# Moving the Z operand sum of the Winograd panels from the vector engine to an accumulating DMA on the gpsimd queue, with its own semaphore

A Trainium2 kernel in raw Bass, reviewed for correctness before it was run.

## The reference

~~~python
import jax, jax.numpy as jnp
from jax import lax
import numpy as np
D_MODEL = 2048
BATCH = 1
SEQ = 256
DEPTH = 1
CHUNK = 64
HEAD_DIM = 64
A_Q_HEADS = D_MODEL // 2 // HEAD_DIM
A_KV_HEADS = A_Q_HEADS // 8
A_GROUP = A_Q_HEADS // A_KV_HEADS
A_WINDOW = 128
A_WINDOW_CHUNKS = A_WINDOW // CHUNK
B_HEADS = D_MODEL // 2 // HEAD_DIM
B_LEFT_CHUNKS = 8
B_REL_CLIP = 256
T5_BUCKETS = 32
T5_MAX_DIST = 128
D_FF = -(-8 * D_MODEL // (3 * 256)) * 256
A_QW = A_Q_HEADS * HEAD_DIM
A_KVW = A_KV_HEADS * HEAD_DIM
B_W = B_HEADS * HEAD_DIM
IN_COLS = A_QW + 2 * A_KVW + 3 * B_W + 2 * D_MODEL
EPS = 1e-6
NEG = -1e30
kernel_name = 'hybrid_swa_sink_chunk_relbias_block'
def rms_norm(x, g):
    xf = x.astype(jnp.float32)
    y = xf * lax.rsqrt(jnp.mean(xf * xf, axis=-1, keepdims=True) + EPS)
    return (y * g.astype(jnp.float32)).astype(x.dtype)
def chunk_band(t, n_left):
    nc = t.shape[1]
    pad = [(0, 0)] * t.ndim
    pad[1] = (n_left, 0)
    tp = jnp.pad(t, pad)
    return jnp.concatenate([tp[:, s:s + nc] for s in range(n_left + 1)], axis=2)
def band_valid(n_chunks, n_left):
    c = jnp.arange(n_chunks)[:, None]
    j = jnp.arange((n_left + 1) * CHUNK)[None, :]
    return (c - n_left) * CHUNK + j >= 0
def band_rel(n_left):
    i = np.arange(CHUNK)[:, None]
    j = np.arange((n_left + 1) * CHUNK)[None, :]
    return j - n_left * CHUNK - i
def t5_bucket(rel):
    nb = T5_BUCKETS // 2
    max_exact = nb // 2
    ret = (rel > 0).astype(np.int32) * nb
    n = np.abs(rel)
    large = max_exact + (np.log(np.maximum(n, 1) / max_exact) / np.log(T5_MAX_DIST / max_exact) * (nb - max_exact)).astype(np.int32)
    large = np.minimum(large, nb - 1)
    return (ret + np.where(n < max_exact, n, large)).astype(np.int32)
def mixer_a(q, k, v, q_g, k_g, sink, t5_bias):
    b, s, _ = q.shape
    nc = s // CHUNK
    n_left = A_WINDOW_CHUNKS - 1
    q = rms_norm(q.reshape(b, s, A_Q_HEADS, HEAD_DIM), q_g).reshape(b, nc, CHUNK, A_KV_HEADS, A_GROUP, HEAD_DIM)
    k = rms_norm(k.reshape(b, s, A_KV_HEADS, HEAD_DIM), k_g).reshape(b, nc, CHUNK, A_KV_HEADS, HEAD_DIM)
    v = v.reshape(b, nc, CHUNK, A_KV_HEADS, HEAD_DIM)
    k_band = chunk_band(k, n_left)
    v_band = chunk_band(v, n_left)
    logits = jnp.einsum('bcqhgd,bckhd->bhgcqk', q, k_band).astype(jnp.float32) * HEAD_DIM ** -0.5
    bucket = t5_bucket(band_rel(n_left))
    bias = t5_bias.astype(jnp.float32)[bucket]
    bias = jnp.transpose(bias, (2, 0, 1)).reshape(A_KV_HEADS, A_GROUP, 1, CHUNK, -1)
    valid = band_valid(nc, n_left)[:, None, :]
    logits = jnp.where(valid, logits + bias, NEG)
    sink_logit = jnp.broadcast_to(sink.astype(jnp.float32).reshape(A_KV_HEADS, A_GROUP, 1, 1, 1), logits.shape[:-1] + (1,))
    probs = jax.nn.softmax(jnp.concatenate([logits, sink_logit], axis=-1), axis=-1)[..., :-1]
    o = jnp.einsum('bhgcqk,bckhd->bcqhgd', probs.astype(v_band.dtype), v_band)
    return o.reshape(b, s, A_QW)
def mixer_b(q, k, v, q_g, k_g, rel_bias):
    b, s, _ = q.shape
    nc = s // CHUNK
    n_left = B_LEFT_CHUNKS
    q = rms_norm(q.reshape(b, s, B_HEADS, HEAD_DIM), q_g).reshape(b, nc, CHUNK, B_HEADS, HEAD_DIM)
    k = rms_norm(k.reshape(b, s, B_HEADS, HEAD_DIM), k_g).reshape(b, nc, CHUNK, B_HEADS, HEAD_DIM)
    v = v.reshape(b, nc, CHUNK, B_HEADS, HEAD_DIM)
    k_band = chunk_band(k, n_left)
    v_band = chunk_band(v, n_left)
    logits = jnp.einsum('bcqhd,bckhd->bhcqk', q, k_band).astype(jnp.float32) * HEAD_DIM ** -0.5
    idx = np.clip(band_rel(n_left), -B_REL_CLIP, B_REL_CLIP) + B_REL_CLIP
    bias = rel_bias.astype(jnp.float32)[:, idx][:, None]
    valid = band_valid(nc, n_left)[:, None, :]
    logits = jnp.where(valid, logits + bias, NEG)
    probs = jax.nn.softmax(logits, axis=-1)
    o = jnp.einsum('bhcqk,bckhd->bcqhd', probs.astype(v_band.dtype), v_band)
    return o.reshape(b, s, B_W)
def setup_inputs(seed: int = 0) -> dict:
    key = jax.random.key(seed)
    ks = jax.random.split(key, 17)
    def nrm(k, shape, scale):
        return jax.random.normal(k, shape, jnp.float32) * scale
    return {
        'x': nrm(ks[0], (BATCH, SEQ, D_MODEL), 1.0),
        'norm_mix_g': 1.0 + nrm(ks[1], (DEPTH, D_MODEL), 0.02),
        'w_in': nrm(ks[2], (DEPTH, D_MODEL, IN_COLS), D_MODEL ** -0.5),
        'q_norm_a': 1.0 + nrm(ks[3], (DEPTH, HEAD_DIM), 0.02),
        'k_norm_a': 1.0 + nrm(ks[4], (DEPTH, HEAD_DIM), 0.02),
        'sink_a': nrm(ks[5], (DEPTH, A_Q_HEADS), 1.0),
        't5_bias': nrm(ks[6], (T5_BUCKETS, A_Q_HEADS), 0.3),
        'q_norm_b': 1.0 + nrm(ks[7], (DEPTH, HEAD_DIM), 0.02),
        'k_norm_b': 1.0 + nrm(ks[8], (DEPTH, HEAD_DIM), 0.02),
        'rel_bias_b': nrm(ks[9], (DEPTH, B_HEADS, 2 * B_REL_CLIP + 1), 0.3),
        'w_branch_a': nrm(ks[10], (DEPTH, A_QW, D_MODEL), A_QW ** -0.5),
        'w_branch_b': nrm(ks[11], (DEPTH, B_W, D_MODEL), B_W ** -0.5),
        'w_out': nrm(ks[12], (DEPTH, D_MODEL, D_MODEL), D_MODEL ** -0.5),
        'norm_ffn_g': 1.0 + nrm(ks[13], (DEPTH, D_MODEL), 0.02),
        'w_ffn_gate': nrm(ks[14], (DEPTH, D_MODEL, D_FF), D_MODEL ** -0.5),
        'w_ffn_up': nrm(ks[15], (DEPTH, D_MODEL, D_FF), D_MODEL ** -0.5),
        'w_ffn_down': nrm(ks[16], (DEPTH, D_FF, D_MODEL), D_FF ** -0.5),
    }
def reference(x, norm_mix_g, w_in, q_norm_a, k_norm_a, sink_a, t5_bias, q_norm_b, k_norm_b, rel_bias_b, w_branch_a, w_branch_b, w_out, norm_ffn_g, w_ffn_gate, w_ffn_up, w_ffn_down):
    sizes = (A_QW, A_KVW, A_KVW, B_W, B_W, B_W, D_MODEL, D_MODEL)
    offsets = np.cumsum(sizes)[:-1].tolist()
    h = x
    for l in range(DEPTH):
        xn = rms_norm(h, norm_mix_g[l])
        proj = xn @ w_in[l]
        q_a, k_a, v_a, q_b, k_b, v_b, g_a, g_b = jnp.split(proj, offsets, axis=-1)
        o_a = mixer_a(q_a, k_a, v_a, q_norm_a[l], k_norm_a[l], sink_a[l], t5_bias)
        o_b = mixer_b(q_b, k_b, v_b, q_norm_b[l], k_norm_b[l], rel_bias_b[l])
        merged = jax.nn.sigmoid(g_a) * (o_a @ w_branch_a[l]) + jax.nn.sigmoid(g_b) * (o_b @ w_branch_b[l])
        h = h + merged @ w_out[l]
        hn = rms_norm(h, norm_ffn_g[l])
        h = h + (jax.nn.silu(hn @ w_ffn_gate[l]) * (hn @ w_ffn_up[l])) @ w_ffn_down[l]
    return h
_drawn_inputs = setup_inputs
def setup_inputs(seed=0):
    import zlib
    import numpy as np
    out = dict(_drawn_inputs(seed))
    spreads = {}
    factors = {'norm_mix_g': 8.0,
     'q_norm_a': 8.0,
     'k_norm_a': 8.0,
     'sink_a': 8.0,
     'q_norm_b': 8.0,
     'k_norm_b': 8.0,
     'norm_ffn_g': 3.788}
    for name, (base, spread) in spreads.items():
        noise = np.random.default_rng([zlib.crc32(name.encode()), seed]).standard_normal(out[name].shape)
        drawn = base * np.exp(spread * noise) if base else spread * noise
        out[name] = __import__('jax').numpy.asarray(drawn.astype(out[name].dtype))
    for name, factor in factors.items():
        out[name] = (out[name] * factor).astype(out[name].dtype)
    return out
~~~

## The kernel before

This version passed the check below.

Parts that the change does not touch are left out, as marked.

~~~python
from contextlib import ExitStack
import numpy as np
import concourse.bass as bass
from concourse import mybir
F32 = mybir.dt.float32
F32R = mybir.dt.float32r
ACT = mybir.ActivationFunctionType
ALU = mybir.AluOpType
AX = mybir.AxisListType
P = 128
COLS = 512
GROUP = COLS // P
HD = 64
PIECE_KT = 2
CHUNK_KT = 4
RAW_SLOTS = 4
SPLIT_SLOTS = 4
BIAS_SLOTS = 4
FF_BLOCKS = 4
UNIT_KT = 4
UNIT = UNIT_KT * COLS
HI_SLOTS = 4
LO_SLOTS = 3
QUAD_SLOTS = 6
EPS = 1e-6
NEG = -1e30
REL = 384
SPINS = (6, 6, 12, 4)
ORIGIN = 255
# ... lines 30 to 112 left out
class Panel:
# ... lines 114 to 120 left out
    def add_products(self):
# ... lines 122 to 125 left out
        for half in range(2):
            for i in range(rest):
                name = f"N{2 * half + i}"
                self.add_unit(name, name, (2 + i) * UNIT_KT)
    def index(self, *names):
        return max(self.unit[name].index for name in names if name in self.unit)
    @property
# ... lines 133 to 144 left out
FIRST_ORDER = ("O0", "O1", "M1", "O2", "M5", "O3", "M6", "M2", "M7", "N0", "M3", "N1", "M4")
ORDER = ("M1", "N2-", "M5", "N3-", "M6", "M2", "M7", "N0", "M3", "N1", "M4")
SHORT_ORDER = ("M1", "N2-", "M5", "N3-", "M6", "M2", "M7", "M3", "M4", "N0")
# ... lines 148 to 215 left out
def build(nc, x, norm_mix_g, w_in, q_norm_a, k_norm_a, sink_a, t5_bias, q_norm_b, k_norm_b, rel_bias_b,
          w_branch_a, w_branch_b, w_out, norm_ffn_g, w_ffn_gate, w_ffn_up, w_ffn_down, onehot, out):
    _, S, D = x.shape
    T = S // P
    KT = D // P
    NB = D // COLS
    QA, QB = w_branch_a.shape[1], w_branch_b.shape[1]
    KVA = (w_in.shape[2] - QA - 3 * QB - 2 * D) // 2
    HA = QA // HD
    KVH = KVA // HD
    PAIRS = QA // P
    NATT = 2 * PAIRS
    NH = COLS // HD
    NG = 2 * KT + 4
    HP = P // 2
    assert T == 2 and KVA == P and QA == QB and HA == t5_bias.shape[1] and S == 4 * HD
    jobs, segments = plan(D, QA, KVA, QB)
    PIECES = jobs[-1].piece0 + jobs[-1].pieces
# ... lines 234 to 236 left out
    SETS = 2 + max(j.set for j in jobs if j.set is not None)
    FIRST_OUT = next(j.piece0 for j in jobs if j.kind == "out")
# ... lines 239 to 242 left out
    with ExitStack() as ctx:
# ... lines 244 to 252 left out
        def sem(name):
            return ctx.enter_context(nc.semaphore(name))
# ... lines 255 to 335 left out
        table = nc.dram_tensor("bias_table_a", [HA, REL], F32, kind="Internal").ap()
        bank = [ctx.enter_context(nc.psum_tensor(f"bank{i}", [P, COLS], F32)) for i in range(8)]
        S_BANK, T_BANK = 4, 6
        first_landed = [sem(f"first_landed{i}") for i in range(KT // PIECE_KT)]
        landed = [sem(f"landed{i}") for i in range(RAW_SLOTS)]
        hi_ready = sem("hi_ready")
        lo_ready = sem("lo_ready")
        piece_used = sem("piece_used")
        x_landed = [sem(f"x_landed{i}") for i in range(KT // PIECE_KT)]
# ... lines 345 to 386 left out
        o_ready = sem("o_ready")
        ga_ready = sem("ga_ready")
        ga_open = sem("ga_open")
        gb_open = sem("gb_open")
        branch_a_gated = sem("branch_a_gated")
        branch_b_gated = sem("branch_b_gated")
        merged = sem("merged")
        rows_hi = sem("rows_hi")
        mT_ready = sem("mT_ready")
        fT_ready = sem("fT_ready")
        quad_landed = [sem(f"quad_landed{i}") for i in range(QUAD_SLOTS)]
        sum_ready = sem("sum_ready")
        a_summed = sem("a_summed")
        c_summed = sem("c_summed")
        part_landed = sem("part_landed")
        tail_ready = sem("tail_ready")
        out_stored = sem("out_stored")
        q_summed = sem("q_summed")
        m1_copied = sem("m1_copied")
        m5_copied = sem("m5_copied")
        c_seeded = sem("c_seeded")
        e_seeded = sem("e_seeded")
        x21_ready = sem("x21_ready")
        xs_summed = sem("xs_summed")
        xs_hi_ready = sem("xs_hi_ready")
        xs_ready = sem("xs_ready")
        f21_ready = sem("f21_ready")
        fs_summed = sem("fs_summed")
        fs_hi_ready = sem("fs_hi_ready")
        fs_ready = sem("fs_ready")
        h_stored = sem("h_stored")
        evacuated0 = sem("evacuated0")
        evacuated1 = sem("evacuated1")
        out_added0 = sem("out_added0")
        out_added1 = sem("out_added1")
        h_ready = sem("h_ready")
        gate_open = sem("gate_open")
        gate_ready = sem("gate_ready")
        hidden_ready = sem("hidden_ready")
        lhs = {"x": (xT_hi, xT_lo), "o": (oT_hi, oT_lo), "m": (mT_hi, mT_lo)}
        flhs = {"gu": (xT_hi, xT_lo, xs_hi, xs_lo), "down": (fT_hi, fT_lo, fs_hi, fs_lo)}
        def evacuated(j):
            return {"qk": lambda: (heads_ready, j.set + 1), "kv": lambda: (heads_ready, j.set + 1),
# ... lines 430 to 438 left out
        def columns(j):
            return bass.ds(j.n * COLS, COLS) if not isinstance(j.n, int) else slice(j.n * COLS, (j.n + 1) * COLS)
        def columns_of(n):
            return slice(n * COLS, (n + 1) * COLS)
        def downs_before(panel):
            return len([p for p in panels if p.kind == "down" and p.n < panel.n])
        def hidden_turned(panel):
            return T * panel.col - panel.block - (panel.block_slot > 0)
        def groups(n):
            return bass.ds(n * GROUP, GROUP) if not isinstance(n, int) else slice(n * GROUP, (n + 1) * GROUP)
        def tokens(t):
            return slice(t * P, (t + 1) * P)
        def by_group(tile):
            return tile.rearrange("p (k s) -> p k s", k=GROUP)
        def scores_of(tile, e, t):
            return tile[:, e, 0:2 * P] if t else tile[:, e, 2 * P:3 * P]
        def att_step(j, k, ahead):
            a = j.piece0 + k - ATT_PIECE0 - ahead
            return a if a >= 0 and isinstance(j.off, int) else -1
        def run(engine, do_job):
            for segment in segments:
                if isinstance(segment, list):
                    for j in segment:
                        do_job(j)
                else:
                    first, second, count = segment
                    with engine.Fori(0, count) as i:
                        for a, b in zip(first, second):
                            do_job(stepped(a, b, i))
        def sums(panel, name):
            return {"P": 3 * panel.n + 1, "R": 3 * panel.n + 2, "Z": 3 * panel.n + 3}[name]
        def a_bank(panel):
            return bank[0]
        def b_bank(panel):
            return bank[1]
        def c_bank(panel):
            return bank[2 + 2 * ((panel.n + 1) % 2)]
        def e_bank(panel):
            return bank[3 + 2 * ((panel.n + 1) % 2)]
        block = ctx.enter_context(nc.Block())
        @block.sync
        def _(sp):
            x_view = x[0].rearrange("(t p) d -> p t d", p=P)
            out_view = out[0].rearrange("(t p) d -> p t d", p=P)
            def load_chunk(j, q):
                c = j.piece0 // 2 + q
                slot = c % RAW_SLOTS
                if c >= RAW_SLOTS:
                    sp.wait_ge(lo_ready, 2 * (c - RAW_SLOTS) + 2 + j.off)
                w = weights[j.weight]
                rows = slice(j.row0 + q * CHUNK_KT * P, j.row0 + (q + 1) * CHUNK_KT * P)
                src = w[0, rows, bass.ds(j.col0, j.cols)].rearrange("(k p) n -> p k n", p=P)
                dst = raw[:, slot, 0:CHUNK_KT * j.cols].rearrange("p (k n) -> p k n", n=j.cols)
                sp.dma_start(dst, src).then_inc(landed[slot], 16)
            def load_first(j, k):
                width = PIECE_KT * P
                cs = slice(k * width, (k + 1) * width)
                sp.dma_start(x_rows[:, :, cs], x_view[:, :, cs]).then_inc(x_landed[k], 16)
                src = weights[j.weight][0, cs, bass.ds(j.col0, j.cols)].rearrange("(k p) n -> p k n", p=P)
                dst = raw[:, k // 2, k % 2 * PIECE_KT * COLS:(k % 2 + 1) * PIECE_KT * COLS]
                sp.dma_start(dst.rearrange("p (k n) -> p k n", n=COLS), src).then_inc(first_landed[k], 16)
            def load_bias(i):
                b, n = i % 2, i // 2
                slot = i % BIAS_SLOTS
                if i >= BIAS_SLOTS:
                    sp.wait_ge(scores_read, i - BIAS_SLOTS + 1)
                if b:
                    src, pitch, origin = rel_bias_b, rel_bias_b.shape[2], (rel_bias_b.shape[2] - 1) // 2 - ORIGIN
# ... lines 507 to 510 left out
                for p0, key0, keys in parts:
                    rows = bass.AP(src.tensor, src.offset + 2 * n * pitch + origin + p0 + key0,
                                   [[1, HP], [pitch, 2], [1, keys]])
                    sp.dma_start(bias[p0:p0 + HP, slot, :, key0:key0 + keys], rows).then_inc(bias_landed[slot], 16)
            def do_job(j):
                for q in range(j.pieces // 2):
# ... lines 517 to 522 left out
                    if i >= 0 and i // 2 < NATT:
                        if i == 0:
                            sp.wait_ge(table_stored, 16)
                            sp.wait_ge(masks_ready, 1)
                        load_bias(i // 2)
                if j.kind == "bb" and j.first:
                    sp.wait_ge(o_ready, NATT)
                    sp.dma_start(h[:], x_view).then_inc(h_landed, 16)
            sp.dma_start(mix_rows[:], norm_mix_g[0].rearrange("(k p) -> k p", p=P)).then_inc(mix_landed, 16)
            run(sp, do_job)
            def load_quad(load):
                panel, name, slot, freed = load.panel, load.name, load.slot, load.freed
                if freed is None:
                    if slot < RAW_SLOTS:
                        sp.wait_ge(lo_ready, PIECES - 2 * RAW_SLOTS + 2 * slot + 2)
                    else:
                        sp.wait_ge(piece_used, FIRST_OUT)
                elif freed[0] == "sum":
                    sp.wait_ge(sum_ready, sums(freed[1], "Z"))
                else:
                    sp.wait_ge(lo_ready, freed[1] + 1)
                if panel.kind == "out":
                    w, row0, col0 = w_out, load.kt0 * P, panel.col * COLS
                elif panel.kind == "gu":
                    w, row0 = (w_ffn_gate, w_ffn_up)[load.half], load.kt0 * P
                    col0 = panel.col * COLS
                else:
                    w, row0 = w_ffn_down, (panel.row + load.kt0) * P
                    col0 = (2 * panel.col + load.half) * COLS
                src = w[0, row0:row0 + UNIT_KT * P, col0:col0 + COLS].rearrange("(k p) n -> p k n", p=P)
                sp.dma_start(quad[slot][:].rearrange("p (k n) -> p k n", n=COLS), src).then_inc(quad_landed[slot], 16)
            for load in loads:
                load_quad(load)
            last = panels[-1]
            cs = slice(2 * last.col * COLS, 2 * (last.col + 1) * COLS)
            last_gu = [panel for panel in panels if panel.kind == "gu"][-1]
            sp.wait_ge(piece_used, last_gu.index("M3", "M7") + 1)
            sp.wait_ge(out_added0, 16 * (last.down - last.col))
            sp.wait_ge(out_added1, 16 * (last.down - last.col))
            sp.dma_start(part[:], out_view[:, :, cs]).then_inc(part_landed, 16)
            sp.wait_ge(tail_ready, 2)
            sp.dma_start(out_view[:, :, cs][:, :, 0:COLS], part[:, :, 0:COLS]).then_inc(out_stored, 16)
            for t in range(T):
                sp.wait_ge(tail_ready, 3 + t)
                sp.dma_start(out_view[:, t, cs][:, COLS:], part[:, t, COLS:]).then_inc(out_stored, 16)
            sp.wait_ge(out_added0, 16 * last.down)
            sp.wait_ge(out_added1, 16 * last.down)
            sp.wait_ge(out_stored, 48)
        @block.gpsimd
        def _(pool):
            steps = [0]
            def in_order(ins):
                steps[0] += 1
                ins.then_inc(pool_step, 1)
                pool.wait_ge(pool_step, steps[0])
            in_order(nc.gpsimd.memset(ident[:], 0.0))
            nc.gpsimd.affine_select(out=ident[:], in_=ident[:], compare_op=ALU.not_equal, fill=1.0, base=0,
                                    pattern=[[-1, P]], channel_multiplier=1).then_inc(ident_ready, 1)
            in_order(nc.gpsimd.memset(minus_half[:], -0.5))
            pool.dma_start(g_rows[0:KT, :], norm_ffn_g[0].rearrange("(k p) -> k p", p=P)).then_inc(g_landed, 16)
            for r, g in enumerate((q_norm_a, k_norm_a, q_norm_b, k_norm_b)):
                pool.dma_start(g_rows[KT + r:KT + r + 1, :],
                              bass.AP(g.tensor, g.offset, [[HD, 1], [0, 2], [1, HD]])).then_inc(g_landed, 16)
            pool.dma_start(sink[:], bass.AP(sink_a.tensor, sink_a.offset, [[0, P], [1, HA]])).then_inc(sink_landed, 16)
            pool.dma_start(t5[:], t5_bias).then_inc(t5_landed, 16)
            pool.dma_start(t5_hot[:], onehot).then_inc(t5_landed, 16)
            def rsqrt(dst, mean, sums, n, width, ready):
                in_order(nc.gpsimd.tensor_scalar(mean, sums, 1.0 / n, EPS, ALU.mult, ALU.add))
                nc.gpsimd.tensor_tensor(dst, mean, minus_half[:, 0:width], ALU.pow).then_inc(ready, 1)
            pool.wait_ge(x_ss_ready, T)
            rsqrt(x_rs[:], x_ms[:], x_ss[:], D, T, x_rs_ready)
            pool.wait_ge(table_copied, 1)
            pool.dma_start(table, table_sb[:]).then_inc(table_stored, 16)
            for j in (j for j in jobs if j.kind in ("qk", "kv")):
                width = T * (j.cols if j.kind == "qk" else KVA) // HD
                pool.wait_ge(q_ss_ready, j.set + 1)
                if j.set:
                    pool.wait_ge(heads_normed, j.set)
                rsqrt(q_rs[:, 0:width], q_ms[:, 0:width], q_ss[:, 0:width], HD, width, q_rs_ready)
            out_view = out[0].rearrange("(t p) d -> p t d", p=P)
            def store_h(n):
                cs = columns_of(n)
                pool.wait_ge(h_ready, n + 1)
                pool.dma_start(out_view[:, :, cs], h[:, :, cs]).then_inc(h_stored, 16)
            for n in range(NB - 1):
                store_h(n)
            def sum_q(panel):
                pool.wait_ge(quad_landed[panel.slot["22"]], panel.landed["22"])
                pool.wait_ge(sum_ready, sums(panel, "P"))
                pool.dma_start(quad[panel.slot["12"]][:], quad[panel.slot["22"]][:],
                               accum_op=ALU.add).then_inc(q_summed, 16)
            def add_out(panel, half):
                evacuated, added = ((evacuated0, out_added0), (evacuated1, out_added1))[half]
                cs = slice((2 * panel.col + half) * COLS, (2 * panel.col + half + 1) * COLS)
                pool.wait_ge(evacuated, T * (panel.down + 1))
                pool.dma_start(out_view[:, :, cs], evac[:], accum_op=ALU.add).then_inc(added, 16)
            for panel in panels:
                sum_q(panel)
                if panel.n == 0:
                    store_h(NB - 1)
                    pool.wait_ge(h_sum_ready, 1)
                    rsqrt(h_rs[:], h_ms[:], h_sum[:], D, T, h_rs_ready)
                    pool.wait_ge(h_stored, 16 * NB)
                if panel.prev is not None and panel.prev.kind == "down":
                    add_out(panel.prev, 0)
                    add_out(panel.prev, 1)
        @block.scalar
        def _(act):
            A = nc.scalar.activation
            def split_hi(j, k):
                p = j.piece0 + k
                c = p // 2
                if j.prev is None:
                    act.wait_ge(first_landed[p], 16)
                else:
                    act.wait_ge(landed[c % RAW_SLOTS], 16 * (c // RAW_SLOTS) + 2 * j.off)
                if p >= SPLIT_SLOTS:
                    act.wait_ge(piece_used, p - SPLIT_SLOTS + 1 + j.off)
                w = PIECE_KT * j.cols
                A(w_hi[:, p % SPLIT_SLOTS, 0:w], raw[:, c % RAW_SLOTS, (p % 2) * w:(p % 2 + 1) * w],
                  ACT.Copy).then_inc(hi_ready, 1)
            def out_of_psum(j, dst, cols, func=ACT.Copy, scale=x_rs):
                for t in range(T):
                    ins = A(dst(t), bank[2 * j.pair + t][:, cols], func, scale=scale[:, t:t + 1])
                return ins
            def gained_to_hi(i):
# ... lines 649 to 653 left out
            def scaled_to_hi(n):
                act.wait_ge(scaled_ready, n + 1)
                ts = 1 if n == 0 else T
                A(xT_hi[:, groups(n), :].rearrange("p k (t s) -> p t k s", t=T)[:, 0:ts],
                  staged[:].rearrange("p t (k s) -> p t k s", k=GROUP)[:, 0:ts], ACT.Copy).then_inc(scaled_hi, 1)
            def turned_to_hi(j, dst, at_group):
                act.wait_ge(turned, j.set + 1)
                for t in range(T):
                    A(dst[:, groups(at_group), tokens(t)], bank[T_BANK + t][:].rearrange("p (k s) -> p k s", k=GROUP),
                      ACT.Copy).then_inc(rows_hi, 1)
            def turned_to_heads(j):
# ... lines 665 to 667 left out
                for t in range(T):
                    if j.kind == "kv":
                        dst, kvs = kT_a[:, :, tokens(t)], KVH
                        scale = g_col[:, 2 * KT + 1:2 * KT + 2]
                    else:
                        dst, kvs = qT[:, groups(j.n), tokens(t)], GROUP
                        if j.n < (QA + QB) // COLS:
                            dst = dst[:, :, ::-1]
                            b = j.n // (QA // COLS)
                            scale = gq[:, b:b + 1]
                        else:
                            scale = g_col[:, 2 * KT + 3:2 * KT + 4]
                    A(dst, bank[T_BANK + t][:, 0:kvs * P].rearrange("p (k s) -> p k s", k=kvs), ACT.Copy,
                      scale=scale).then_inc(qk_ready, 1)
            def follow(j, k):
# ... lines 683 to 702 left out
                if j.kind == "gb" and k == 3:
                    act.wait_ge(ga_ready, NB)
                    if not j.first:
                        act.wait_ge(merged, j.n)
                    for t in range(T):
# ... lines 708 to 744 left out
            def do_job(j):
                for k in range(j.pieces):
# ... lines 747 to 749 left out
                        gained_to_hi(k)
                    split_hi(j, k)
                    if j.prev is jobs[0] and k < T:
                        for q in range(KT // PIECE_KT):
                            act.wait_ge(x_landed[q], 16)
                        A(squares[:, k, :], x_rows[:, k, :], ACT.Square,
                          accum_out=x_ss[:, k:k + 1]).then_inc(x_ss_ready, 1)
                    if j.prev is not None:
                        follow(j.prev, k)
                    a = att_step(j, k, SPLIT_SLOTS)
                    if a >= 0:
                        if a % 2 == 0 and a // 2 < NATT:
                            exp_scores(a // 2)
                        if 1 <= a // 2 <= NATT:
                            (split_o if a % 2 else copy_probT)(a // 2 - 1)
            run(act, do_job)
            def unit_hi(u):
                panel, slot = u.panel, u.panel.slot[u.raw]
                if u.name in ("M5", "M6", "M4"):
                    act.wait_ge(sum_ready, sums(panel, {"M5": "P", "M6": "R", "M4": "Z"}[u.name]))
                elif u.name == "M7":
                    act.wait_ge(q_summed, 16 * (panel.n + 1))
                else:
                    act.wait_ge(quad_landed[slot], panel.landed[u.raw])
                act.wait_ge(piece_used, u.hi_after)
                if u.hi == HI_SLOTS - 1:
                    act.wait_ge(xT_ready, KT // PIECE_KT + NB)
                A(u_hi[u.hi][:], quad[slot][:], ACT.Copy).then_inc(hi_ready, 1)
            def gate_opened(panel, t):
                if t == 0:
                    act.wait_ge(a_summed, panel.n + 1)
                    if panel.col == 0:
                        act.wait_ge(h_rs_ready, 1)
                    else:
                        act.wait_ge(turned, SETS + panel.col)
                    if panel.block and panel.block_slot == 0:
                        act.wait_ge(out_added1, 16 * downs_before(panel))
                else:
                    act.wait_ge(piece_used, panel.b_done + 1)
                A(side_a[:, t, :], (a_bank, b_bank)[t](panel)[:], ACT.Sigmoid, scale=h_rs[:, t:t + 1]).then_inc(gate_open, 1)
            def evacuate(panel, half, t):
                if t == 0:
                    if half:
                        act.wait_ge(out_added0, 16 * (panel.down + 1))
                    elif panel.prev.kind == "down":
                        act.wait_ge(out_added1, 16 * panel.down)
                    else:
                        act.wait_ge(turned, SETS + panel.prev.col + 1)
                if half:
                    act.wait_ge(piece_used, panel.c_done + 1)
                elif t:
                    act.wait_ge(piece_used, panel.b_done + 1)
                else:
# ... lines 803 to 805 left out
            def copy_m5(panel):
                act.wait_ge(piece_used, panel.unit["M5"].index + 1)
                if panel.n:
                    act.wait_ge(e_seeded, panel.n)
                A(m5, by_group(e_bank(panel)[:]), ACT.Copy).then_inc(m5_copied, 1)
            def copy_m1(panel):
                act.wait_ge(piece_used, panel.unit["M1"].index + 1)
                before = panel.prev
                if before is None:
                    act.wait_ge(h_ready, NB - 1)
                elif before.kind == "gu":
                    act.wait_ge(gate_ready, T * (before.col + 1))
                else:
                    act.wait_ge(evacuated0, T * (before.down + 1))
                A(b_bank(panel)[:], a_bank(panel)[:], ACT.Copy).then_inc(m1_copied, 1)
            def hidden_hi(panel):
# ... lines 822 to 883 left out
        def _(dve):
            V = nc.vector
# ... lines 886 to 890 left out
            def split_lo(j, k):
# ... lines 892 to 894 left out
                V.tensor_tensor(w_lo[:, p % SPLIT_SLOTS, 0:w],
                                raw[:, p // 2 % RAW_SLOTS, (p % 2) * w:(p % 2 + 1) * w],
                                w_hi[:, p % SPLIT_SLOTS, 0:w].bitcast(F32), ALU.subtract).then_inc(lo_ready, 1)
            def gained_to_lo(i):
                dve.wait_ge(x_hi_ready, i + 1)
# ... lines 900 to 935 left out
            def follow(j, k):
# ... lines 937 to 967 left out
                if j.kind == "bb" and k == 3:
# ... lines 969 to 973 left out
                    dve.wait_ge(turned, j.set)
                    V.tensor_tensor(staged[:], side_a[:], side_b[:], ALU.add).then_inc(merged, 1)
                if j.kind == "bb" and k == 5:
                    turned_to_lo(mT_hi, mT_lo, j.n, j.n, mT_ready)
                if j.kind == "out":
# ... lines 979 to 983 left out
                    if k == 6:
# ... lines 985 to 988 left out
                        if j.n == 1:
                            V.tensor_tensor(by_group(xs[:, 0, :]), x21, by_group(staged[:, 1, :]), ALU.subtract)
                            in_order(V.scalar_tensor_tensor(xs[:, 1, :], xs[:, 2, :], -1.0, staged[:, 1, :],
                                                            ALU.mult, ALU.subtract))
                            V.tensor_tensor(xs[:, 3, :], xs[:, 1, :], staged[:, 0, :], ALU.add).then_inc(xs_summed, 1)
                    if k == 7 and j.n == 1:
                        dve.wait_ge(xs_hi_ready, 1)
# ... lines 996 to 1049 left out
            def do_job(j):
                for k in range(j.pieces):
# ... lines 1052 to 1054 left out
                    if j.prev is None and k == 6:
# ... lines 1056 to 1059 left out
                        for b in range(2):
                            V.tensor_scalar(gq[:, b:b + 1], g_col[:, 2 * KT + 2 * b:2 * KT + 2 * b + 1],
                                            float(HD) ** -0.5, None, ALU.mult).then_inc(g_ready, 1)
                    if j.prev is not None:
                        follow(j.prev, k)
                    a = att_step(j, k, SPLIT_SLOTS - 1)
# ... lines 1066 to 1072 left out
                            if 1 <= a // 2 <= NATT:
                                copy_probT(a // 2 - 1)
                            if a // 2 < NATT:
                                softmax_scale(a // 2)
            run(dve, do_job)
            def unit_lo(u):
                dve.wait_ge(hi_ready, u.index + 1)
                dve.wait_ge(piece_used, u.lo_after)
                V.tensor_tensor(u_lo[u.lo][:], quad[u.panel.slot[u.raw]][:], u_hi[u.hi][:].bitcast(F32),
                                ALU.subtract).then_inc(lo_ready, 1)
            def sum_p(panel):
                dve.wait_ge(quad_landed[panel.slot["12"]], panel.landed["12"])
                dst = quad[panel.slot["11"]][:]
                V.tensor_tensor(dst, dst, quad[panel.slot["12"]][:], ALU.add).then_inc(sum_ready, 1)
            def sum_r(panel):
                dve.wait_ge(quad_landed[panel.slot["22"]], panel.landed["22"])
                dst = quad[panel.slot["11"]][:]
                V.tensor_tensor(dst, dst, quad[panel.slot["22"]][:], ALU.add).then_inc(sum_ready, 1)
            def sum_z(panel):
                dst = quad[panel.slot["21"]][:]
                V.tensor_tensor(dst, dst, quad[panel.slot["11"]][:], ALU.add).then_inc(sum_ready, 1)
            def seed_c(panel):
                dve.wait_ge(piece_used, panel.unit["M6"].index + 1)
                two_back = panel.prev.prev if panel.prev is not None else None
                if panel.n == 1:
                    dve.wait_ge(h_ready, NB)
                if two_back is not None and two_back.kind == "down":
                    dve.wait_ge(evacuated1, T * (two_back.down + 1))
                dve.wait_ge(m5_copied, panel.n + 1)
                V.tensor_tensor(by_group(c_bank(panel)[:]), m5, by_group(b_bank(panel)[:]),
                                ALU.subtract).then_inc(c_seeded, 1)
            def seed_e(panel):
                dve.wait_ge(piece_used, panel.unit["M7"].index + 1)
                V.tensor_tensor(by_group(e_bank(panel)[:]), m5, by_group(b_bank(panel)[:]),
                                ALU.subtract).then_inc(e_seeded, 1)
            def gated(panel, t):
                dve.wait_ge(gate_open, T * panel.col + t + 1)
                V.scalar_tensor_tensor(side_a[:, t, :], (a_bank, b_bank)[t](panel)[:], h_rs[:, t:t + 1], side_a[:, t, :],
                                       ALU.mult, ALU.mult).then_inc(gate_ready, 1)
            def hidden(panel, t):
                if t:
                    dve.wait_ge(piece_used, panel.c_done + 1)
# ... lines 1115 to 1119 left out
            def hidden_lo(panel):
# ... lines 1121 to 1128 left out
                if panel.block_slot == 1:
                    V.tensor_tensor(by_group(fs[:, 0, :]), f21, by_group(top[1]), ALU.subtract)
                    in_order(V.scalar_tensor_tensor(fs[:, 1, :], fs[:, 2, :], -1.0, top[1], ALU.mult, ALU.subtract))
                    V.tensor_tensor(fs[:, 3, :], fs[:, 1, :], top[0], ALU.add).then_inc(fs_summed, 1)
                for t in range(1 if first else T):
                    V.tensor_tensor(fT_lo[:, groups(panel.block_slot), tokens(t)], by_group(top[t]),
# ... lines 1135 to 1139 left out
            def add_last_to_h():
                dve.wait_ge(piece_used, last_out.unit[f"O{KT // UNIT_KT - 1}"].index + 1)
                for t in range(T):
                    cs = columns_of(NB - 1)
                    ins = V.tensor_tensor(h[:, t, cs], bank[2 + t][:], h[:, t, cs], ALU.add)
                ins.then_inc(h_ready, 1)
            def first_unit(u):
# ... lines 1147 to 1150 left out
                    add_to_h(jobs[-1], h_ready)
                if u.name == "M1":
                    sum_p(panel)
                if u.name == "M5":
                    sum_r(panel)
                if u.name == "O3":
                    scale_h(NB - 2, SETS - 1)
                if u.name == "M6":
                    scaled_to_lo(NB - 2)
                if u.name == "M2":
                    add_last_to_h()
                if u.name == "M7":
                    seed_c(panel)
                if u.name == "N0":
                    scale_h(NB - 1, SETS)
                if u.name == "M3":
                    seed_e(panel)
                    scaled_to_lo(NB - 1)
                    sum_z(panel)
                if u.name == "M4":
                    dve.wait_ge(h_ss_ready, T * NB)
                    V.tensor_reduce(h_sum[:], h_ss[:], AX.X, ALU.add).then_inc(h_sum_ready, 1)
            def next_unit(panel, u):
                before = panel.prev
                gu = before.kind == "gu"
                own = u.panel is panel
                unit_lo(u)
                if u.name == "M1":
                    sum_p(panel)
                    if gu:
                        gated(before, 0)
                if u.name == "M5" and gu:
                    gated(before, 1)
                if u.name == "N3" and not own or u.name == "M5" and "N3" not in before.unit:
                    sum_r(panel)
                if u.name == "M2":
                    sum_z(panel)
                    if gu:
                        hidden(before, 0)
                if u.name == "M7":
                    if gu:
                        hidden(before, 1)
                    seed_c(panel)
                if u.name == "M3":
                    seed_e(panel)
                if gu and (u.name == "N1" or u.name == "M3" and "N1" not in panel.unit):
                    hidden_lo(before)
                if u.name == "M4" and gu and before.block_slot == 1:
                    forms_lo(before)
            for u in panels[0].order:
                first_unit(u)
            for panel in panels[1:]:
                for u in panel.order:
                    next_unit(panel, u)
            def add_part(half, t):
                which = ((a_bank, b_bank), (c_bank, e_bank))[half][t]
                dst = part[:, t, half * COLS:(half + 1) * COLS]
                V.tensor_tensor(dst, which(panels[-1])[:], dst, ALU.add).then_inc(tail_ready, 1)
            dve.wait_ge(part_landed, 16)
            dve.wait_ge(piece_used, max(panels[-1].a_done, panels[-1].b_done) + 1)
# ... lines 1211 to 1217 left out
        def _(pe):
            M = nc.tensor.matmul
# ... lines 1220 to 1240 left out
            def scores(i):
# ... lines 1242 to 1246 left out
                for t in (1, 0):
                    for e in range(2):
                        rows = slice(e * HD, (e + 1) * HD)
                        keys = slice(0, (t + 1) * P)
                        k = qT[rows, 2 * PAIRS + n, keys] if b else kT_a[rows, 2 * n // (HA // KVH), keys]
                        dst = bank[S_BANK + e][:, 0:2 * P] if t else bank[S_BANK + e][:, 2 * P:3 * P]
                        ins = M(dst, qT[rows, b * PAIRS + n, tokens(t)], k, start=True, stop=True)
                ins.then_inc(scores_ready, 1)
# ... lines 1255 to 1284 left out
            def multiply(j, k):
                p = j.piece0 + k
                hi, lo = lhs[j.lhs]
                pe.wait_ge(lo_ready, p + 1 + j.off)
                if j.prev is None:
                    pe.wait_ge(xT_ready, k + 1)
# ... lines 1291 to 1336 left out
            run(pe, do_job)
            def product(u, dst, a_hi, a_lo, start):
                hi, lo = u_hi[u.hi], u_lo[u.lo]
                for k in range(UNIT_KT):
# ... lines 1341 to 1377 left out
            def out_unit(u):
                pe.wait_ge(lo_ready, u.index + 1)
                if u.kt0 == 0:
                    pe.wait_ge(h_ready, NB - 2)
                for t in range(T):
                    ins = product(u, bank[2 + t], *rows_of((mT_hi, mT_lo), u.kt0, t), u.kt0 == 0)
                ins.then_inc(piece_used, 1)
            def unit(u):
                panel = u.panel
                before = panel.prev
                pe.wait_ge(lo_ready, u.index + 1)
                if u.name == "M1":
                    if before is None:
# ... lines 1391 to 1393 left out
                    else:
                        pe.wait_ge(evacuated0, T * before.down + 1)
                    left_ready(panel, 0)
                    ins = product(u, a_bank(panel), *own(panel, 0, 0), True)
                if u.name == "M5":
# ... lines 1399 to 1403 left out
                    elif two_back is not None:
                        pe.wait_ge(evacuated1, T * (two_back.down + 1))
                    if panel.kind == "gu":
                        pe.wait_ge(xs_ready, 1)
# ... lines 1408 to 1450 left out
_INS = ["x", "norm_mix_g", "w_in", "q_norm_a", "k_norm_a", "sink_a", "t5_bias", "q_norm_b", "k_norm_b", "rel_bias_b",
# ... lines 1452 to 1460 left out
def kernel(**inputs):
# ... lines 1462 to 1465 left out
    for name in _INS + ["onehot"]:
        a = t5_one_hot() if name == "onehot" else np.ascontiguousarray(inputs[name])
        arrays[f"in_{name}"] = a
        args.append(nc.dram_tensor(f"in_{name}", a.shape, mybir.dt.from_np(a.dtype), kind="ExternalInput").ap())
    out = nc.dram_tensor("out", inputs["x"].shape, F32, kind="ExternalOutput").ap()
# ... lines 1471 to 1474 left out
~~~

## The change

Each panel forms Z by adding the finished R operand in slot "11" into slot "21". That addition leaves the vector engine's queue and becomes an accumulating DMA from gpsimd, issued as the existing Q sum is. A new semaphore `z_summed` counts 16 per panel and replaces the third `sum_ready` increment, both for M4's split and for refilling freed weight slots. The aim is to take one full-width elementwise pass per panel off the vector engine, with the DMA running beside compute.

~~~diff
--- before.py
+++ after.py
@@ -401,8 +401,9 @@
         part_landed = sem("part_landed")
         tail_ready = sem("tail_ready")
         out_stored = sem("out_stored")
         q_summed = sem("q_summed")
+        z_summed = sem("z_summed")
         m1_copied = sem("m1_copied")
         m5_copied = sem("m5_copied")
         c_seeded = sem("c_seeded")
         e_seeded = sem("e_seeded")
@@ -465,9 +466,9 @@
                     with engine.Fori(0, count) as i:
                         for a, b in zip(first, second):
                             do_job(stepped(a, b, i))
         def sums(panel, name):
-            return {"P": 3 * panel.n + 1, "R": 3 * panel.n + 2, "Z": 3 * panel.n + 3}[name]
+            return {"P": 2 * panel.n + 1, "R": 2 * panel.n + 2}[name]
         def a_bank(panel):
             return bank[0]
         def b_bank(panel):
             return bank[1]
@@ -537,9 +538,9 @@
                         sp.wait_ge(lo_ready, PIECES - 2 * RAW_SLOTS + 2 * slot + 2)
                     else:
                         sp.wait_ge(piece_used, FIRST_OUT)
                 elif freed[0] == "sum":
-                    sp.wait_ge(sum_ready, sums(freed[1], "Z"))
+                    sp.wait_ge(z_summed, 16 * (freed[1].n + 1))
                 else:
                     sp.wait_ge(lo_ready, freed[1] + 1)
                 if panel.kind == "out":
                     w, row0, col0 = w_out, load.kt0 * P, panel.col * COLS
@@ -610,8 +611,13 @@
                 pool.wait_ge(quad_landed[panel.slot["22"]], panel.landed["22"])
                 pool.wait_ge(sum_ready, sums(panel, "P"))
                 pool.dma_start(quad[panel.slot["12"]][:], quad[panel.slot["22"]][:],
                                accum_op=ALU.add).then_inc(q_summed, 16)
+            def sum_z(panel):
+                pool.wait_ge(sum_ready, sums(panel, "R"))
+                pool.wait_ge(lo_ready, panel.unit["M2"].index + 1)
+                pool.dma_start(quad[panel.slot["21"]][:], quad[panel.slot["11"]][:],
+                               accum_op=ALU.add).then_inc(z_summed, 16)
             def add_out(panel, half):
                 evacuated, added = ((evacuated0, out_added0), (evacuated1, out_added1))[half]
                 cs = slice((2 * panel.col + half) * COLS, (2 * panel.col + half + 1) * COLS)
                 pool.wait_ge(evacuated, T * (panel.down + 1))
@@ -624,8 +630,10 @@
                     rsqrt(h_rs[:], h_ms[:], h_sum[:], D, T, h_rs_ready)
                     pool.wait_ge(h_stored, 16 * NB)
                 if panel.prev is not None and panel.prev.kind == "down":
                     add_out(panel.prev, 0)
+                sum_z(panel)
+                if panel.prev is not None and panel.prev.kind == "down":
                     add_out(panel.prev, 1)
         @block.scalar
         def _(act):
             A = nc.scalar.activation
@@ -764,10 +772,12 @@
                             (split_o if a % 2 else copy_probT)(a // 2 - 1)
             run(act, do_job)
             def unit_hi(u):
                 panel, slot = u.panel, u.panel.slot[u.raw]
-                if u.name in ("M5", "M6", "M4"):
-                    act.wait_ge(sum_ready, sums(panel, {"M5": "P", "M6": "R", "M4": "Z"}[u.name]))
+                if u.name in ("M5", "M6"):
+                    act.wait_ge(sum_ready, sums(panel, {"M5": "P", "M6": "R"}[u.name]))
+                elif u.name == "M4":
+                    act.wait_ge(z_summed, 16 * (panel.n + 1))
                 elif u.name == "M7":
                     act.wait_ge(q_summed, 16 * (panel.n + 1))
                 else:
                     act.wait_ge(quad_landed[slot], panel.landed[u.raw])
@@ -1087,11 +1097,8 @@
             def sum_r(panel):
                 dve.wait_ge(quad_landed[panel.slot["22"]], panel.landed["22"])
                 dst = quad[panel.slot["11"]][:]
                 V.tensor_tensor(dst, dst, quad[panel.slot["22"]][:], ALU.add).then_inc(sum_ready, 1)
-            def sum_z(panel):
-                dst = quad[panel.slot["21"]][:]
-                V.tensor_tensor(dst, dst, quad[panel.slot["11"]][:], ALU.add).then_inc(sum_ready, 1)
             def seed_c(panel):
                 dve.wait_ge(piece_used, panel.unit["M6"].index + 1)
                 two_back = panel.prev.prev if panel.prev is not None else None
                 if panel.n == 1:
@@ -1165,9 +1172,8 @@
                     scale_h(NB - 1, SETS)
                 if u.name == "M3":
                     seed_e(panel)
                     scaled_to_lo(NB - 1)
-                    sum_z(panel)
                 if u.name == "M4":
                     dve.wait_ge(h_ss_ready, T * NB)
                     V.tensor_reduce(h_sum[:], h_ss[:], AX.X, ALU.add).then_inc(h_sum_ready, 1)
             def next_unit(panel, u):
@@ -1182,12 +1188,10 @@
                 if u.name == "M5" and gu:
                     gated(before, 1)
                 if u.name == "N3" and not own or u.name == "M5" and "N3" not in before.unit:
                     sum_r(panel)
-                if u.name == "M2":
-                    sum_z(panel)
-                    if gu:
-                        hidden(before, 0)
+                if u.name == "M2" and gu:
+                    hidden(before, 0)
                 if u.name == "M7":
                     if gu:
                         hidden(before, 1)
                     seed_c(panel)
~~~

## The check

The check is the build for the chip, then a run in the instruction-level simulator with its race detector on. The run must end, and the outputs must be finite and agree with the reference within bounds. The ways it can end:

A. it passes
B. a data race: two accesses to the same memory (SBUF, PSUM or DRAM) that nothing orders, a PSUM bank conflict among them
C. a semaphore race: a wait that different increments can meet, or an increment or clear that is not ordered with a wait and can change what the wait sees
D. deadlock or hang: instructions wait on each other for ever, whether the build finds the cycle, the simulator stops, or the run times out
E. NaN or inf turns up in an output or on the way
F. wrong values: finite, but they differ from the reference by more than the check allows
G. a read of memory that was never written or still holds another tile's data, or an access out of bounds
H. the build refuses the kernel: no space, an operand or instruction that the hardware rules do not allow, or a check of the builder such as low-precision accumulation
I. the chip stops the program with an error

## The review, before the run

**Semaphore counts.** The vector engine now raises `sum_ready` twice per panel, in `sum_p` and then `sum_r`. `sums` returns 2n+1 and 2n+2, and panel n+1's P follows panel n's R in DVE order. The visible waits on `sum_ready` (M5, M6, `sum_q`, `sum_z`) ask only for P or R. `z_summed` gets 16 per panel, and both waits on it ask for `16 * (n + 1)`. Gpsimd issues panel n+1's Z only after that panel's R and M2, and nothing shows two Z transfers confusing a wait. The counts are consistent.

**Slot "21".** M2 reads it raw on ACT (`unit_hi`) and DVE (`unit_lo`). The DMA then updates it in place. `pool.wait_ge(lo_ready, panel.unit["M2"].index + 1)` covers both reads, since `unit_lo` itself waits for `hi_ready`. M4 reads the slot after `z_summed`. Safe.

**Slot "11".** The DMA reads R after `sum_ready` reaches R. M6 only reads the slot. M6 precedes M2 in all three order tuples, so a refill that waits for `z_summed` also follows M6's reads. Safe.

**DMA form.** An SBUF-to-SBUF transfer with `accum_op=ALU.add` from gpsimd is what `sum_q` already does on the same quad tiles. The Trainium skill's "DMA: Bandwidth & Descriptors" ties accumulation to the gpsimd path and warns about other accesses to the same bytes in flight. The waits above exclude such accesses. Numerically it is the same addition.

**Program order on gpsimd.** This deserves the least trust, because the new transfer sits in an in-order queue behind other waits. For panel 0 the queue is:

1. `sum_q(panel)`, which needs P and quad "22".
2. `store_h(NB - 1)`, which needs `h_ready` at NB. `add_last_to_h` provides that at M2.
3. `pool.wait_ge(h_sum_ready, 1)`, then the `rsqrt`, then `pool.wait_ge(h_stored, 16 * NB)`.
4. `sum_z(panel)`, which raises `z_summed` to 16.

The producer for step 3 is in `first_unit`, under `if u.name == "M4":`, as `V.tensor_reduce(h_sum[:], ...).then_inc(h_sum_ready, 1)`. Every unit needs its `unit_lo`. No such call appears in the visible body after the elided opening lines, so it runs in those lines, ahead of the M4 branch, as in `next_unit`.

DVE therefore reaches the reduction only after `unit_lo(M4)`, which begins with `dve.wait_ge(hi_ready, u.index + 1)`. That count needs ACT's `unit_hi(M4)`, because ACT raises `hi_ready` once per unit in order. `unit_hi(M4)` now begins with `act.wait_ge(z_summed, 16 * (panel.n + 1))`, which is 16 for panel 0.

The cycle on panel 0 is:

- gpsimd waits for `h_sum_ready` = 1 before issuing Z.
- DVE raises `h_sum_ready` only after M4's low split.
- DVE's low split waits for ACT's high split of M4.
- ACT's high split waits for `z_summed` = 16, which gpsimd has not issued.

`z_summed` stays at 0 and `h_sum_ready` stays at 0. No other visible line raises either one. In the earlier version `sum_z` ran on DVE at M3, before the M4 branch, so gpsimd's wait for `h_sum_ready` did not gate M4. SP also stops at any refill that waits for panel 0's Z, and PE stops at M4's `lo_ready`.

**Later panels.** For `down` predecessors, `sum_z` sits between the two `add_out` calls. It depends on `evacuated0` and M2's low split. `add_out(panel.prev, 1)` behind it may be delayed, but no visible line closes a cycle there. Execution does not get that far.

**Other outcomes.** No new uninitialised read, out-of-bounds access or PSUM access appears. Nothing changed runs before the stall in a way that would race or give wrong values.

Chances: A 3%, B 2%, C 1%, D 91%, E 0.5%, F 1%, G 0.5%, H 0.5%, I 0.5%.

Forecast: D

## The result

The version deadlocked.

~~~text
DeadlockException: Deadlock detected!
simulate(): machine quiescent with 7 timeline(s) still parked — deadlock:
  core 0 I-1795: parked on SemWait { wait: SyncWait { sync_type: semaphore, id: 191, ant_name: Some("z_summed"), wait_mode: sem_ge_imm, wait_value: Some(16), wait_reg: None }, receive_overhead_ns: 4 }
  core 0 I-3608: parked on SemWait { wait: SyncWait { sync_type: semaphore, id: 112, ant_name: Some("hi_ready"), wait_mode: sem_ge_imm, wait_value: Some(205), wait_reg: None }, receive_overhead_ns: 11 }
  core 0 I-425: parked on SemWait { wait: SyncWait { sync_type: semaphore, id: 191, ant_name: Some("z_summed"), wait_mode: sem_ge_imm, wait_value: Some(16), wait_reg: None }, receive_overhead_ns: 0 }
  core 0 I-7370: parked on SemWait { wait: SyncWait { sync_type: semaphore, id: 113, ant_name: Some("lo_ready"), wait_mode: sem_ge_imm, wait_value: Some(205), wait_reg: None }, receive_overhead_ns: 12 }
  core 0 I-750: parked on SemWait { wait: SyncWait { sync_type: semaphore, id: 144, ant_name: Some("h_sum_ready"), wait_mode: sem_ge_imm, wait_value: Some(1), wait_reg: None }, receive_overhead_ns: 35 }
  core 0 I-752: parked on DeviceAcquire { device: Engine { engine: Pool, component: WAIT_STAGE }, role: OTHER, parts: DeviceParts { mask: 65535, mode: 0 } }
  core 0 I-755: parked on DeviceAcquire { device: Engine { engine: Pool, component: WAIT_STAGE }, role: OTHER, parts: DeviceParts { mask: 65535, mode: 0 } }
  Core 0: DVE waits for ACT, ACT waits for PL, PL waits for DVE.
  The program has branches, so an instruction said to be still to come may never run.
  Core 0: DVE is stuck at I-3608 (EventSemaphore, just before kernel.py:1091): hi_ready (Sem112) is 204 and must be >= 205. ACT I-1796 (Activation, kernel.py:787) would add 1, but comes 1 instruction after I-1795, where ACT is stuck; 174 more instructions would add to it.
  Core 0: ACT is stuck at I-1795 (EventSemaphore, just before kernel.py:787): z_summed (Sem191) is 0 and must be >= 16. PL I-756 (DMACopy, kernel.py:618) would add 16, but comes 3 instructions after I-750, where PL is stuck; 16 more instructions would add to it.
  Core 0: PL is stuck at I-750 (TensorScalarPtr, kernel.py:591): h_sum_ready (Sem144) is 0 and must be >= 1. DVE I-3611 (TensorReduce, kernel.py:1178) would add 1, but comes 2 instructions after I-3608, where DVE is stuck.
[cut]
~~~

## The repair

A later version passed the same check. Against the failing version:

~~~diff
--- before.py
+++ after.py
@@ -620,24 +620,26 @@
             def add_out(panel, half):
                 evacuated, added = ((evacuated0, out_added0), (evacuated1, out_added1))[half]
                 cs = slice((2 * panel.col + half) * COLS, (2 * panel.col + half + 1) * COLS)
                 pool.wait_ge(evacuated, T * (panel.down + 1))
                 pool.dma_start(out_view[:, :, cs], evac[:], accum_op=ALU.add).then_inc(added, 16)
             for panel in panels:
                 sum_q(panel)
                 if panel.n == 0:
                     store_h(NB - 1)
+                    sum_z(panel)
                     pool.wait_ge(h_sum_ready, 1)
                     rsqrt(h_rs[:], h_ms[:], h_sum[:], D, T, h_rs_ready)
                     pool.wait_ge(h_stored, 16 * NB)
                 if panel.prev is not None and panel.prev.kind == "down":
                     add_out(panel.prev, 0)
-                sum_z(panel)
+                if panel.n:
+                    sum_z(panel)
                 if panel.prev is not None and panel.prev.kind == "down":
                     add_out(panel.prev, 1)
         @block.scalar
         def _(act):
             A = nc.scalar.activation
             def split_hi(j, k):
                 p = j.piece0 + k
                 c = p // 2
                 if j.prev is None:
~~~

## Which parts matter

Each of these was run through the same check:

- only the part of the repair at lines 629 to 629 (from `pool.wait_ge(h_sum_ready, 1)`) of the failing version: failed with a data race ("RaceCondition: Single-core race (core 0) / READ(quad0_54) without proper synchronization with prior op WRITE(quad0_54) that updates quad_landed0 to 32, but this READ only waited on quad_landed0 >= 16. Both are SDMA packets (numbered per (queue, engine) ring, over the whole run, in the order their producers registered them): prior is packets on HWDGE queue of SP (qSPDynamicHW) engines 0,1,2,3,4,5,6,7,8,9,10,11,12,13,14,15 (#156 on engine 0); current is packets on SWDGE queue 0 (qPoolDynamic) engines 0,1,2,3,4,5,6,7,8,9,10,11,12,13,14,15 (#15 on engine 0):")
- only the part of the repair at lines 634 to 634 (from `sum_z(panel)`) of the failing version: deadlocked, as before

## Why

**The fault.** The change makes gpsimd the producer of panel 0's Z sum. It also places that transfer behind a gpsimd wait that can be met only after Z has been used.

The three queues, each in code order on panel 0:

- **gpsimd:** `sum_q(panel)`, `store_h(NB - 1)`, `pool.wait_ge(h_sum_ready, 1)`, the `rsqrt`, `pool.wait_ge(h_stored, 16 * NB)`, then `sum_z(panel)`. The `h_sum_ready` wait stands before the transfer that raises `z_summed`.
- **ACT:** `unit_hi` for M4 runs `act.wait_ge(z_summed, 16 * (panel.n + 1))`, then the copy that raises `hi_ready`.
- **DVE:** `unit_lo` for M4 runs `dve.wait_ge(hi_ready, u.index + 1)`. Only afterwards, in the M4 branch of `first_unit`, does `V.tensor_reduce(h_sum[:], ...)` raise `h_sum_ready`.

Gpsimd therefore waits for DVE, DVE for ACT, and ACT for gpsimd.

**The report.** ACT is parked at I-1795 with `z_summed` 0, needing 16, which is `16 * (0 + 1)` for panel 0. DVE is parked at I-3608 with `hi_ready` 204, needing 205. Its `TensorReduce`, I-3611, comes 2 instructions later. That instruction exists only in the M4 branch of panel 0, so the unit held up is panel 0's M4. Gpsimd is parked at I-750, the `TensorScalarPtr` of `rsqrt`, on `h_sum_ready` 0. The `DMACopy` I-756 from `sum_z` comes 3 instructions after I-750, by the tool's count. The other parked waits, on `z_summed` 16 and `lo_ready` 205, ask for values that this cycle withholds.

Before the change, Z ran on DVE in the M3 branch of `first_unit`. M3 precedes M4 in `FIRST_ORDER`, and Z did not stand behind gpsimd's `h_sum_ready` wait, so the cycle did not exist.

**The repair.**

- The inserted `sum_z(panel)` above `pool.wait_ge(h_sum_ready, 1)` breaks the cycle. What now stands ahead of panel 0's Z in this loop is the landing of quad "22", P and R, `h_ready` reaching `NB` in `add_last_to_h` at M2, and M2's low split. M2 precedes M4, so none of these needs Z.
- `if panel.n:` keeps panel 0 from issuing Z a second time lower in the loop.

**What the partial runs show.** The inserted call alone failed with a data race on `quad0_54` instead of the deadlock. Without the guard, panel 0 issues Z twice. The first transfer takes `z_summed` to 16 and lets SP refill a slot freed by the sum; the second can then touch the refilled slot. This fits the message: SP's write takes `quad_landed0` to 32, while the gpsimd transfer waited only for 16. The duplicate, which stands behind the `h_sum_ready` wait and so comes after M4's splits, would also add whatever slot "11" then holds into slot "21" and put every later `z_summed` count one panel ahead. These last effects follow from the code and were not run separately.

The guard alone deadlocked as before. It leaves the `h_sum_ready` wait where it was and removes panel 0's only Z transfer.

Both parts are therefore needed: the first removes the deadlock, and the second prevents the race that the first would bring. Together they cure the fault: they change when the transfer is issued and leave the waits inside `sum_z` as they were. No line of the repair is idle.

**Not settled.** The race message does not name the kernel line of the reading transfer, and the slot map of panel 0 is left out. That the reader is the duplicate Z is the reading that best fits.

## On a chip

It would very probably hang on a chip too: the three waits depend on each other through in-order engine queues, and no other increment shown can release them. This rests on the code and on the Trainium skill's "Debugging Trainium Hangs", which lists an unsatisfiable set of semaphore waits as a cause of kernel hangs; it was not run on a chip.

## The review in hindsight

The review was right, and it chose the right letter. The deciding step was to write out gpsimd's queue for panel 0 in program order instead of checking only the waits inside `sum_z`. Those waits looked complete for slots "21" and "11", and the review had already found them safe.

From there it looked up the producers of `h_ready` and `h_sum_ready`, two of the waits ahead of the transfer. It found `h_sum_ready` in the `if u.name == "M4":` branch of `first_unit` and followed M4's low split back to `act.wait_ge(z_summed, 16 * (panel.n + 1))`. The tool names the same three engines and the same three semaphores.

The place of `unit_lo` in `first_unit` lay in left-out lines. The review said so and inferred it; the report confirms the inference, with DVE parked 2 instructions before the `TensorReduce`. Its prediction that `z_summed` and `h_sum_ready` stay at 0 also matches. No real flaw shows.

## What to carry to other kernels

When work moves to another engine's in-order queue, list every wait already ahead of it in that queue and trace each to its producer; if a producer needs the moved result, the queues close a cycle. Do this for the first trip separately, since one-time work such as the `if panel.n == 0:` block may stand only there. When the repair moves a call for one trip, check that the old call no longer runs on that trip: here the inserted call without its guard ended in a data race.
